# A change to a kernel

A Trainium2 kernel in raw Bass. Each change is traced through the code before it is run; then its result is given, and at the end why.

## The inputs

From the reference program:

~~~python
D_MODEL = 1024
BATCH = 1
SEQ = 256
DEPTH = 1
MEM_LEN = 256
RMS_EPS = 1e-6
SB_HEADS = 16
SB_HEAD_DIM = 64
SB_WIDTH = SB_HEADS * SB_HEAD_DIM
SB_BLOCK = 128
SSM_EXPAND = 2
SSM_INNER = SSM_EXPAND * D_MODEL
SSM_HEAD_DIM = 64
SSM_HEADS = SSM_INNER // SSM_HEAD_DIM
SSM_GROUPS = 4
SSM_STATE = 128
SSM_CONV = 4
SSM_CHUNK = 128
SSM_CONV_DIM = SSM_INNER + 2 * SSM_GROUPS * SSM_STATE
XA_HEADS = 4
XA_HEAD_DIM = D_MODEL // XA_HEADS
FFN_HIDDEN = ((8 * D_MODEL + 767) // 768) * 256
IN_SIZES = (SB_WIDTH, SB_WIDTH, SB_WIDTH, SSM_INNER, SSM_CONV_DIM, SSM_HEADS, D_MODEL, D_MODEL)
IN_WIDTH = 3 * SB_WIDTH + SSM_INNER + SSM_CONV_DIM + SSM_HEADS + 2 * D_MODEL
DEPTH_2 = 2
N_MIXERS = 3
HEAD_DIM = 64
N_MIX_HEADS = 12
MIX_WIDTH = N_MIX_HEADS * HEAD_DIM
N_MEM_HEADS = 4
MEM_WIDTH = N_MEM_HEADS * HEAD_DIM
OUT_WIDTH = MIX_WIDTH + MEM_WIDTH
Q_BLOCK = 128
MLA_Q_RANK = 256
MLA_KV_RANK = 128
MLA_NOPE_DIM = 64
MLA_ROPE_DIM = 32
MLA_V_DIM = 64
ROPE_THETA = 10000.0
def setup_inputs(seed=0):
    out = dict(first_inputs(seed))
    for name, value in second_inputs(seed + 1).items():
        if name != "x":
            out[name + "_2"] = value
    return out
def setup_inputs(seed=0):
    import zlib
    import numpy as np
    out = dict(_drawn_inputs(seed))
    spreads = {}
    factors = {'conv_b': 5.692,
     'g_ssm_norm': 3.977,
     'g_post_mix': 3.158,
     'g_pre_xa': 4.147,
     'g_mem': 2.731,
     'g_post_xa': 3.94,
     'g_pre_ffn': 3.745,
     'g_post_ffn': 5.345,
     'norm_mix_2': 3.481,
     'mem_norm_2': 8.0,
     'mem_q_gain_2': 8.0,
     'mem_k_gain_2': 8.0,
     'fox_q_gain_2': 8.0,
     'fox_k_gain_2': 8.0,
     'mla_qa_norm_2': 8.0,
     'mla_kva_norm_2': 5.242,
     'mla_q_gain_2': 8.0,
     'mla_k_gain_2': 8.0,
     'ffn_conv_b_2': 8.0}
    for name, (base, spread) in spreads.items():
        noise = np.random.default_rng([zlib.crc32(name.encode()), seed]).standard_normal(out[name].shape)
        drawn = base * np.exp(spread * noise) if base else spread * noise
        out[name] = jnp.asarray(drawn.astype(out[name].dtype))
    for name, factor in factors.items():
        out[name] = (out[name] * factor).astype(out[name].dtype)
    return out
~~~

## The kernel

This version passes the check below. Parts that the changes do not touch are left out, as marked.

~~~python
from contextlib import ExitStack
import math
import concourse.bass as bass
from concourse import mybir
F32 = mybir.dt.float32
F32R = mybir.dt.float32r
I32 = mybir.dt.int32
ALU = mybir.AluOpType
ACT = mybir.ActivationFunctionType
AX = mybir.AxisListType.X
P = 128
SEQ = 256
MT = SEQ // P
D = 1024
KD = D // P
EPS = 1e-6
# ... lines 17 to 26 left out
FFN = 2816
FT = FFN // P
# ... lines 29 to 33 left out
HEADS, HD = 12, 64
MIX = HEADS * HD
MEM_HEADS = 4
# ... lines 37 to 42 left out
Q_RANK, KV_RANK, ROPE = 256, 128, 32
# ... lines 44 to 70 left out
    def at(self, *key):
        assert key not in self.counts, (self.name, key)
        self.n += 1
        self.counts[key] = self.n * self.unit
        return self.sem, self.unit
    def by(self, *key):
        return self.sem, self.unit if self.known is None else self.known[key]
# ... lines 78 to 91 left out
        self.X = [self.X_both[:, part, :, :] for part in range(2)]
# ... lines 93 to 96 left out
        self.res = self.sb("res", [P, MT, D])
        self.ident, self.ones, self.upto, self.beyond, self.neg_from, self.neg_ones, self.strict, self.causal = (
            self.sb(name, [P, P]) for name in ("ident", "ones", "upto", "beyond", "neg_from", "neg_ones", "strict", "causal"))
        self.half_neg = self.sb("half_neg", [P, 64])
        self.cols = self.sb("cols", [P, 5 * P])
# ... lines 102 to 105 left out
        self.parts = self.sb("norm_parts", [P, 20])
# ... lines 107 to 114 left out
        self.psum_a, self.psum_b, self.psum_c = (
            self.ctx.enter_context(nc.psum_tensor(n, [P, w], F32)) for n, w in (("psum_a", 1024), ("psum_b", 1024), ("psum_c", 2048)))
# ... lines 117 to 126 left out
        self.junk_rows = self.put("junk_rows", [P, MT, D], y_lo_at + half)
        at = self.top = -(-self.top // 128) * 128
# ... lines 129 to 144 left out
        self.gain = self.put("gain", [P, D], at + 32768)
# ... lines 146 to 151 left out
        self.hid = [self.put(n, [P, 2, SEQ], o, F32R) for n, o in (("ffn_hidden_hi", at), ("ffn_hidden_lo", at + 2048))]
# ... lines 153 to 156 left out
        self.both = self.put("ffn_both", [P, 2, 2, SEQ], at + 23040)
# ... lines 158 to 177 left out
        self.k_r = self.put("mla_k_r", [P, MT, ROPE], at + 2048)
# ... lines 179 to 185 left out
        self.mem_rstd = self.put("mla_mem_rstd", [P, MT, MEM_HEADS], at + 27104)
# ... lines 187 to 211 left out
        def halves(unit, mat, col, n=512, k0=0, first=0):
            for h in range(2):
                block((unit, first + h), mat, k0 + 4 * h, 4, col, n)
        def square(unit, mat, col=0):
# ... lines 216 to 267 left out
        for layer in range(2):
# ... lines 269 to 279 left out
        self.bank = {name: (self.psum_a, self.psum_b)[j % 2] for j, (name, _) in enumerate(UNITS)}
# ... lines 281 to 284 left out
        self.before = {name: UNITS[j - 2] for j, (name, _) in enumerate(UNITS) if j >= 2}
        del self.before["fmq"], self.before["fvf"]
        self.col_of, at = {}, 0
# ... lines 288 to 301 left out
        self.rounded, self.split, self.used = new("rounded"), new("split"), new("used")
# ... lines 303 to 309 left out
        self.part_made, self.norm_part, self.post_part = new("part_made"), new("norm_part"), new("post_part")
        self.res_added, self.post_sq_act, self.post_gain_dve, self.post_sums, self.post_mean, self.post_root = (
            new(n) for n in ("res_added", "post_sq_act", "post_gain_dve", "post_sums", "post_mean", "post_root"))
# ... lines 313 to 364 left out
    for p, (key, parts) in enumerate(k.pieces):
# ... lines 366 to 377 left out
def act_split(k, n=2):
    act = k.nc.scalar
    for p in range(k.act_split_at, min(k.act_split_at + n, len(k.pieces))):
        (key, parts), s = k.pieces[p], p % SLOTS
        size = parts[0][1] * parts[0][2]
        act.wait_ge(*k.arrived[s].by(*key, parts[-1][0]))
        if p >= SLOTS:
            act.wait_ge(*k.used.by(*k.pieces[p - SLOTS][0]))
        act.activation(k.w_hi[:, s, 0:size], k.raw[:, s, 0:size], ACT.Copy).then_inc(*k.rounded.at(*key))
    k.act_split_at += n
# ... lines 388 to 390 left out
        (key, parts), s = k.pieces[p], p % SLOTS
# ... lines 392 to 398 left out
    key, parts = k.pieces[k.dve_split_at]
    n = parts[0][1] * parts[0][2]
    at = slice(n * j // of, n * (j + 1) // of)
# ... lines 402 to 408 left out
    key, parts = k.pieces[p]
# ... lines 410 to 413 left out
    key, s, at = quarter_of(k, k.act_split_at, h)
# ... lines 415 to 420 left out
def dve_split_quarter(k, h, in_one=False):
    dve = k.nc.vector
    key, s, at = quarter_of(k, k.dve_split_at, h)
    dve.wait_ge(*(k.rounded.by(*key) if in_one else k.rounded_part.by(*key, h)))
    dve.tensor_tensor(k.w_lo[:, s, at], k.raw[:, s, at], k.w_hi[:, s, at].bitcast(F32), ALU.subtract).then_inc(
        *(k.split.at(*key) if h == QUARTERS - 1 else k.split_part.at(*key, h)))
    k.dve_split_at += h == QUARTERS - 1
def three(k, out_ap, l, r, start, stop):
    pe = k.nc.tensor
    pe.matmul(out_ap, l[0], r[0], start=start, stop=False, skip_group_check=True)
    pe.matmul(out_ap, l[0], r[1], start=False, stop=False, skip_group_check=True)
    return pe.matmul(out_ap, l[1], r[0], start=False, stop=stop, skip_group_check=True)
def piece_of(k, key, nk, n):
    s = k.place[key] % SLOTS
    return [w[:, s, 0:nk * n].rearrange("p (k n) -> p k n", n=n) for w in (k.w_hi, k.w_lo)]
def pe_bank(k, unit):
    pe = k.nc.tensor
    before, engines = k.before.get(unit, ("", ""))
# ... lines 439 to 443 left out
    pe, ps = k.nc.tensor, k.bank[unit]
# ... lines 445 to 457 left out
    pe, ps = k.nc.tensor, k.bank[unit]
# ... lines 459 to 471 left out
def pe_natural_half(k, ps, key, act_in, n, half, after=None):
# ... lines 473 to 476 left out
        kk = half * 4 + kt
# ... lines 478 to 486 left out
def act_copy_out(k, unit, dst, scale=1.0):
    act, ps = k.nc.scalar, k.bank[unit]
    act.wait_ge(*k.used.by(unit, 1))
    act.activation(dst, tiles_of(ps[:, 0:512], dst.shape[1]), ACT.Copy, scale=scale).then_inc(*k.out_act.at(unit))
def dve_copy_out(k, unit, dst, scale=1.0):
    dve, ps = k.nc.vector, k.bank[unit]
# ... lines 493 to 495 left out
    at = 8 + 4 * which
    k.nc.scalar.activation(k.junk_rows[:, 0, :], src[:, 0, :], ACT.Square, accum_out=k.squares[:, at:at + 1]).then_inc(*k.norm_sq_act.at(tag))
def dve_norm_sums(k, tag, src, which=0):
    dve, at = k.nc.vector, 8 + 4 * which
    dve.scalar_tensor_tensor(out=k.junk_rows[:, 1, :], in0=src[:, 1, :], scalar=1.0, in1=src[:, 1, :], op0=ALU.mult, op1=ALU.mult,
                             accum_out=k.squares[:, at + 1:at + 2]).then_inc(*k.norm_sq_dve.at(tag))
    sums = k.squares[:, at:at + 2]
# ... lines 503 to 506 left out
    pool, at = k.nc.gpsimd, 8 + 4 * which
# ... lines 508 to 510 left out
    dve, at = k.nc.vector, 8 + 4 * which
# ... lines 512 to 514 left out
    act, at = k.nc.scalar, 8 + 4 * which
    act.wait_ge(*k.norm_root.by(tag))
    act.activation(k.normed_rows[:, 0, :], src[:, 0, :], ACT.Copy, scale=k.squares[:, at + 2:at + 3]).then_inc(*k.scaled_act.at(tag))
def quarter(k, j):
    return k.psum_c[:, 512 * (j % 4):512 * (j % 4) + SEQ]
def pe_turn(k, tag, tiles=range(KD)):
# ... lines 521 to 525 left out
        ps = quarter(k, j)
# ... lines 527 to 534 left out
        ps = quarter(k, j)
# ... lines 536 to 539 left out
def act_turn(k, tag, dst, gain, kd=KD, k_to=0, quarters=False, split_after=None):
    act = k.nc.scalar
    for j in range(kd):
        act.wait_ge(*k.turned.by(tag, j))
        act.activation(dst[0][:, k_to + j, :], quarter(k, j), ACT.Copy,
                       scale=k.cols[:, gain + j:gain + j + 1]).then_inc(*k.hi_made.at(tag, j))
        if j == split_after:
            act_split(k, 1)
        if quarters and j < 2 * QUARTERS - 1:
            act_split_quarter(k, (j + 1) % QUARTERS)
def dve_turn(k, tag, dst, gain, kd=KD, k_to=0, quarters=False, splits={}):
    dve = k.nc.vector
    for j in range(kd):
        if quarters:
            dve_split_quarter(k, j % QUARTERS)
        dve.wait_ge(*k.hi_made.by(tag, j))
        dve.scalar_tensor_tensor(out=dst[1][:, k_to + j, :], in0=quarter(k, j), scalar=k.cols[:, gain + j:gain + j + 1],
                                 in1=dst[0][:, k_to + j, :].bitcast(F32), op0=ALU.mult, op1=ALU.subtract).then_inc(*k.lo_made.at(tag, j))
        if j in splits:
            dve_split_quarter(k, splits[j], True)
def part(c):
    return slice(512 * c, 512 * c + 512)
def act_norm_parts(k, tag, ready):
    for m, c in PARTS:
        k.nc.scalar.wait_ge(*ready(m, c))
        k.nc.scalar.activation(k.junk_rows[:, m, part(c)], k.res[:, m, part(c)], ACT.Square,
                               accum_out=k.parts[:, 2 * m + c:2 * m + c + 1]).then_inc(*k.norm_sq_act.at(tag, m, c))
def dve_norm_means(k, tag):
    dve, x = k.nc.vector, k.parts
    for m in range(MT):
        dve.wait_ge(*k.norm_sq_act.by(tag, m, 0))
        dve.tensor_scalar(x[:, 4 + m:5 + m], x[:, 2 * m:2 * m + 1], 1.0 / D, EPS, ALU.mult, ALU.add).then_inc(*k.norm_part.at(tag, m))
        dve.wait_ge(*k.norm_part.by(tag, m))
        dve.wait_ge(*k.norm_sq_act.by(tag, m, 1))
        dve.scalar_tensor_tensor(out=x[:, 6 + m:7 + m], in0=x[:, 2 * m + 1:2 * m + 2], scalar=1.0 / D, in1=x[:, 4 + m:5 + m], op0=ALU.mult,
                                 op1=ALU.add).then_inc(*k.norm_mean.at(tag, m))
def act_first_squares(k):
    act = k.nc.scalar
    for m in range(MT):
        act.wait_ge(*k.x_in[m, 0].by("x"))
        act.activation(k.junk_rows[:, m, part(0)], k.res[:, m, part(0)], ACT.Square,
                       accum_out=k.parts[:, 2 * m:2 * m + 1]).then_inc(*k.norm_sq_act.at("mix", m, 0))
def dve_first_norm(k):
    dve, x = k.nc.vector, k.parts
    def squares(m):
        rows = k.res[:, m, part(1)]
        dve.wait_ge(*k.x_in[m, 1].by("x"))
        dve.scalar_tensor_tensor(out=k.junk_rows[:, m, part(1)], in0=rows, scalar=1.0, in1=rows, op0=ALU.mult, op1=ALU.mult,
                                 accum_out=x[:, 2 * m + 1:2 * m + 2]).then_inc(*k.norm_sq_dve.at("mix", m))
# ... lines 589 to 605 left out
def pool_norm_roots(k, tag):
    pool = k.nc.gpsimd
    for m in range(MT):
        pool.wait_ge(*k.norm_mean.by(tag, m))
        pool.tensor_tensor(k.parts[:, 8 + m:9 + m], k.parts[:, 6 + m:7 + m], k.half_neg[:, 0:1], ALU.pow).then_inc(*k.norm_root.at(tag, m))
def dve_norm_second(k, tag):
    dve = k.nc.vector
    dve.wait_ge(*k.norm_root.by(tag, 1))
    for c in range(2):
        dve.tensor_scalar(k.normed_rows[:, 1, part(c)], k.res[:, 1, part(c)], k.parts[:, 9:10], None, ALU.mult).then_inc(
            *k.scaled_dve.at(tag, 1, c))
def act_norm_first(k, tag):
    act = k.nc.scalar
    act.wait_ge(*k.norm_root.by(tag, 0))
    for c in range(2):
        act.activation(k.normed_rows[:, 0, part(c)], k.res[:, 0, part(c)], ACT.Copy, scale=k.parts[:, 8:9]).then_inc(
            *k.scaled_act.at(tag, 0, c))
# ... lines 623 to 626 left out
def pe_warm(k, ps, n):
    for _ in range(n):
        k.nc.tensor.matmul(ps[:, 0:P], k.ident[:], k.ident[:], start=True, stop=True)
# ... lines 630 to 632 left out
        mm = pe.transpose(quarter(k, j)[:, m * P:(m + 1) * P], k.normed_rows[:, m, j * P:(j + 1) * P], k.ident[:])
        if m:
            mm.then_inc(*k.turned.at(tag, j))
def pe_turn_parts(k, tag):
    pe = k.nc.tensor
    pe.wait_ge(*k.scaled_act.by(tag, 0, 0))
    pe_turn_rows(k, tag, 0)
    pe.wait_ge(*k.scaled_dve.by(tag, 1, 0))
    pe_turn_rows(k, tag, 1)
def pe_turn_late(k, tag, kk):
    pe = k.nc.tensor
    if kk == 0:
        pe.wait_ge(*k.scaled_act.by(*((tag, 1, 1) if tag == "mix" else (tag, 0, 1))))
        if tag != "mix":
            pe.wait_ge(*k.scaled_dve.by(tag, 1, 1))
    for j in (4 + 2 * kk, 5 + 2 * kk):
        pe.wait_ge(*k.lo_made.by(tag, j - 4))
        for m in range(MT):
            mm = pe.transpose(quarter(k, j)[:, m * P:(m + 1) * P], k.normed_rows[:, m, j * P:(j + 1) * P], k.ident[:])
        mm.then_inc(*k.turned.at(tag, j))
def act_post_parts(k, tag, last):
    for m, c in PARTS:
        k.nc.scalar.wait_ge(*(k.part_made.by(tag, m, c) if (m, c) != (1, 1) else k.used.by(*last)))
        k.nc.scalar.activation(k.junk_rows[:, m, part(c)], k.psum_c[:, D * m + 512 * c:D * m + 512 * c + 512], ACT.Square,
                               accum_out=k.parts[:, 10 + 2 * m + c:11 + 2 * m + c]).then_inc(*k.post_sq_act.at(tag, m, c))
# ... lines 658 to 690 left out
def act_cross_post(k, m, c):
    act = k.nc.scalar
    act.wait_ge(*(k.part_made.by("xo", 0, 1) if (m, c) == (0, 1) else k.used.by(f"xo{c}", 1)))
    act.activation(k.junk_rows[:, m, part(c)], cross_bank(k, m, c), ACT.Square,
                   accum_out=k.parts[:, 10 + 2 * m + c:11 + 2 * m + c]).then_inc(*k.post_sq_act.at("xo", m, c))
# ... lines 696 to 727 left out
def dve_add_parts(k, key, last):
    dve = k.nc.vector
    for m, c in PARTS:
        dve.wait_ge(*(k.part_made.by(*key, m, c) if (m, c) != (1, 1) else k.used.by(*last)))
        r = k.res[:, m, part(c)]
        dve.tensor_tensor(r, k.psum_c[:, D * m + 512 * c:D * m + 512 * c + 512], r, ALU.add).then_inc(*k.res_added.at(*key, m, c))
# ... lines 734 to 738 left out
    act.activation(ps[1], ps[1], ACT.Square, accum_out=sums[1]).then_inc(*k.out_act.at(unit))
# ... lines 740 to 790 left out
        for at in range(0, P, ROPE):
# ... lines 792 to 815 left out
        mm = pe.transpose(ps[:, j * P:j * P + n], k.stage[0:n, j, :], k.ident[0:n, 0:n])
# ... lines 817 to 835 left out
        mm = pe.matmul(z[:, b, SEQ:384], k.k_t[r, j, P:SEQ], k.q_t[r, j, P:SEQ], start=False, stop=False, skip_group_check=True)
# ... lines 837 to 844 left out
        mm = pe.matmul(z[:, b, SEQ:384], k.neg_from[:], L[:, SEQ:384], start=False, stop=True, skip_group_check=True)
# ... lines 846 to 923 left out
    pe, ps = k.nc.tensor, k.bank["att0"]
# ... lines 925 to 985 left out
    act, ps = k.nc.scalar, k.bank[f"ga{c}"]
# ... lines 987 to 996 left out
    act, ps = k.nc.scalar, k.bank[unit]
# ... lines 998 to 1002 left out
    dve, ps = k.nc.vector, k.bank[unit]
# ... lines 1004 to 1014 left out
    pe, ps = k.nc.tensor, k.bank["dt"]
# ... lines 1016 to 1028 left out
        mm = pe.transpose(dt_turn_bank(k)[:, SSM_HEADS * m:SSM_HEADS * (m + 1)], dt_rows(k)[:, m * P:(m + 1) * P],
                          k.ident[0:SSM_HEADS, 0:SSM_HEADS])
# ... lines 1031 to 1041 left out
    dve, ps = k.nc.vector, k.bank["dt"]
# ... lines 1043 to 1060 left out
    at = k.col_of[name] + tap * (XBC // P) + j
    return k.cols[:, at:at + 1]
def act_conv_first(k, unit, u, tile):
    act, ps = k.nc.scalar, k.bank[unit]
    act.wait_ge(*k.used.by(unit, 1))
    for j in range(4):
        t = act.activation(k.conv[:, u, j, :], ps[:, j * SEQ:(j + 1) * SEQ], ACT.Identity,
                           scale=conv_col(k, "conv_w", 3, tile + j), bias=conv_col(k, "conv_b", 0, tile + j))
# ... lines 1069 to 1076 left out
    dve, ps = k.nc.vector, k.bank[unit]
# ... lines 1078 to 1132 left out
        ps = k.bank[unit]
# ... lines 1134 to 1177 left out
        mm = pe.matmul(cb[:, P * c:P * c + P], k.b_t[:, g, P * c:P * c + P], k.c_t[:, g, P * c:P * c + P], start=c == 0, stop=True,
                       skip_group_check=True)
# ... lines 1180 to 1278 left out
        at = 512 * c + (4 * q + h) * SSM_HD
        mm = pe.matmul(k.psum_c[:, at:at + SSM_HD], k.rows[:, g % 2, 2 * c + q, h, :], k.xc[:, g % 2, c, 4 * q + h, :],
                       start=q == 0 and h == 0, stop=True, skip_group_check=True)
# ... lines 1282 to 1428 left out
def act_z_squares(k, g):
# ... lines 1430 to 1433 left out
    for m in range(MT):
        act.activation(k.gated[:, u, m, :], k.y_n[:, m, g * GW:(g + 1) * GW], ACT.Square,
                       accum_out=k.small[:, 8 * u + m:8 * u + m + 1]).then_inc(*k.z_sq.at(g, m))
def dve_z_mean(k, g):
    dve, u = k.nc.vector, g % 2
    sums = k.small[:, 8 * u:8 * u + 2]
# ... lines 1440 to 1462 left out
    at = k.col_of["g_ssm_norm"] + g * 4 + j
# ... lines 1464 to 1468 left out
        (hi, _), src, gain = z_part(k, g, j)
        act.activation(hi, src, ACT.Copy, scale=gain).then_inc(*k.z_hi.at(g, j))
def dve_z_turn(k, g):
    dve = k.nc.vector
    for bank in range(2):
# ... lines 1474 to 1491 left out
def dve_ssm_merge(k, c):
# ... lines 1493 to 1495 left out
    for j in range(2):
        tiles = slice(4 * c + 2 * j, 4 * c + 2 * j + 2)
# ... lines 1498 to 1504 left out
def act_ssm_merge(k, c):
    act = k.nc.scalar
    for j in range(2):
        tiles = slice(4 * c + 2 * j, 4 * c + 2 * j + 2)
# ... lines 1509 to 1512 left out
    ang, kk, red, posf = (k.rot[:, j, :, :] for j in range(4))
# ... lines 1514 to 1528 left out
        for part in two_pi:
# ... lines 1530 to 1558 left out
def act_exp(k, i, b, prob, peak, total, causal):
    act, sc = k.nc.scalar, score_of(k, b)
    act.wait_ge(*k.peak_in.by(i, b))
    for m, (lo, hi) in enumerate(row_parts(causal)):
        act.activation(prob[:, b, lo:hi], sc[:, lo:hi], ACT.Exp, bias=peak[:, b, m:m + 1],
                       accum_out=total[:, b, m:m + 1]).then_inc(*k.exped.at(i, b, m))
# ... lines 1565 to 1600 left out
def pe_cross_scores(k, i):
# ... lines 1602 to 1605 left out
    for b in range(2):
        tiles = range(4 * i + 2 * b, 4 * i + 2 * b + 2)
# ... lines 1608 to 1695 left out
def dve_cross_out(k, i):
    dve, key = k.nc.vector, ("xa", i)
    for b in range(2):
        (hi, lo), o = cross_out(k, i, b)
        dve.wait_ge(*k.o_hi.by(key, b))
        dve.tensor_tensor(lo, o, hi.bitcast(F32), ALU.subtract).then_inc(*k.o_lo.at(key, b))
def ffn_ps(k, h):
    return (k.psum_a, k.psum_b)[h % 2]
def pe_gate_up_first(k, ps, w, after):
    pe = k.nc.tensor
    pe.wait_ge(*k.hi_made.by(after, 0))
# ... lines 1707 to 1710 left out
    pe.wait_ge(*k.lo_made.by(after, 0))
# ... lines 1712 to 1715 left out
def pe_gate_up(k, tag, h, after=None):
    pe, ps, key = k.nc.tensor, ffn_ps(k, h), (tag, "gu", h)
    pe.wait_ge(*k.split.by(*key))
    w = piece_of(k, key, KD, SEQ)
    if h >= 2:
        pe.wait_ge(*k.ffn_both.by(tag, h - 2, 1))
    if after:
        pe_gate_up_first(k, ps, w, after)
    for kt in range(1 if after else 0, KD):
        if after:
            pe.wait_ge(*k.lo_made.by(after, kt))
# ... lines 1727 to 1732 left out
        if after and kt == 1:
            pe_turn_late(k, after, 1)
    mm.then_inc(*k.used.at(*key))
def pe_down(k, tag, h):
    pe, u, key = k.nc.tensor, h % 2, (tag, "dn", h)
    pe.wait_ge(*k.split.by(*key))
    w = [x[:, 0, :] for x in piece_of(k, key, 1, D)]
    pe.wait_ge(*k.ffn_lo.by(tag, h))
    for m in range(MT):
        for n in range(2):
            mm = three(k, k.psum_c[:, D * m + 512 * n:D * m + 512 * n + 512], [x[:, u, m * P:(m + 1) * P] for x in k.hid],
                       [x[:, 512 * n:512 * n + 512] for x in w], h == 0, True)
# ... lines 1745 to 1750 stand in the diff
def act_hidden(k, tag, h, layer):
    act, u = k.nc.scalar, h % 2
    if h >= 2:
        act.wait_ge(*k.ffn_h.by(tag, h - 2))
    if layer is None:
        act.wait_ge(*k.ffn_both.by(tag, h, 0))
        act.activation(k.pre[:, u, 0, :], k.both[:, u, 0, :], ACT.Silu).then_inc(*k.ffn_pre.at(tag, h, 0))
        return
    for j in range(2):
        act.wait_ge(*k.ffn_both.by(tag, h, j))
        act.activation(k.pre[:, u, j, :], k.both[:, u, j, :], ACT.Identity, scale=ffn_col(k, "ffn_conv_w_2", layer, 2, j, h),
# ... lines 1762 to 1764 left out
def dve_hidden(k, tag, h, layer):
# ... lines 1766 to 1768 left out
    for j in range(2):
        dve.tensor_reduce(k.both[:, u, j, :], ps[:, 512 * j:512 * j + 512].rearrange("p (n t) -> p t n", n=2), AX,
                          ALU.add).then_inc(*k.ffn_both.at(tag, h, j))
# ... lines 1772 to 1774 left out
    if layer is None:
        dve.wait_ge(*k.ffn_both.by(tag, h, 1))
# ... lines 1777 to 1793 left out
    dve.tensor_tensor(k.hid[1][:, u, :], k.h32[:, u, :], k.hid[0][:, u, :].bitcast(F32), ALU.subtract).then_inc(*k.ffn_lo.at(tag, h))
def pool_hidden(k, tag, h):
    pool, u = k.nc.gpsimd, h % 2
    pool.wait_ge(*k.ffn_h.by(tag, h))
    if h >= 2:
        pool.wait_ge(*k.used.by(tag, "dn", h - 2))
    pool.tensor_copy(k.hid[0][:, u, :], k.h32[:, u, :]).then_inc(*k.ffn_hi.at(tag, h))
def pe_ffn(k, tag, norm):
    pe = k.nc.tensor
    pe_gate_up(k, tag, 0, norm)
    for h in range(1, FT):
        if tag == "ffn" and h == 6:
            pe.wait_ge(*k.k_mem_in.by())
        pe_gate_up(k, tag, h)
        if tag == "ffn" and h == 5:
            pe.wait_ge(*k.ffn_both.by(tag, 4, 1))
# ... lines 1810 to 1816 stand in the diff
    act.preload_act_table_set("silu_and_others")
    for h in range(FT):
        if layer is None and h == 2:
            act_memory_norm(k)
        act_split(k, 2 if h else 1)
# ... lines 1822 to 1824 left out
def dve_ffn(k, tag, layer):
# ... lines 1826 to 1828 left out
    for h in range(FT):
# ... lines 1830 to 1843 left out
def act_head_sums(k, key, squares, x):
    for m in range(MT):
        k.nc.scalar.activation(squares(m), x(m), ACT.Square).then_inc(*k.head_sq.at(key, m))
def dve_head_sums(k, key, sums, squares):
    dve = k.nc.vector
    for m in range(MT):
        dve.wait_ge(*k.head_sq.by(key, m))
        dve.tensor_reduce(sums[:, m, :], squares(m), AX, ALU.add).then_inc(*k.head_sum.at(key, m))
def dve_head_mean(k, key, sums, dim):
    k.nc.vector.tensor_scalar(sums, sums, 1.0 / dim, EPS, ALU.mult, ALU.add).then_inc(*k.head_mean.at(key))
def pool_head_root(k, key, sums):
    pool, n = k.nc.gpsimd, sums.shape[2]
    pool.wait_ge(*k.head_mean.by(key))
    pool.tensor_tensor(sums, sums, k.half_neg[:, 0:MT * n].rearrange("p (m h) -> p m h", m=MT), ALU.pow).then_inc(*k.head_root.at(key))
def dve_out(k, layer):
    dve = k.nc.vector
    for m, c in PARTS:
        dve.wait_ge(*(k.used.by("out", layer, c, 0) if m else k.part_made.by("out", layer, m, c)))
# ... lines 1862 to 1934 left out
def dve_fox_sums(k, unit):
    dve = k.nc.vector
    _, n, at = fox_rows(k, unit)
    sums = k.fox_rstd[:, :, at, 0:n // HD]
# ... lines 1939 to 1944 left out
def pool_fox_rows(k, unit):
    pool = k.nc.gpsimd
    dst, n, at = fox_rows(k, unit)
    sums = k.fox_rstd[:, :, at, 0:n // HD]
# ... lines 1949 to 2088 left out
def act_fox_exp(k, n):
# ... lines 2090 to 2092 left out
    for b in range(2):
        act.wait_ge(*k.peak_in.by(x.key, b, 1))
        for m, (lo, hi) in enumerate(x.parts):
            act.activation(x.prob[:, b, lo:hi], x.score[b][:, lo:hi], ACT.Exp, bias=k.fpeak[:, x.u, b, m:m + 1],
                           accum_out=k.ftotal[:, x.u, b, m:m + 1]).then_inc(*k.exped.at(x.key, b, m))
# ... lines 2098 to 2192 left out
def take(stream, n):
    for _ in range(n):
        next(stream)
# ... lines 2196 to 2414 left out
def act_lat_squares(k):
    act, ps, sums = k.nc.scalar, k.bank["mla0"], k.squares[:, 0:4]
    act.wait_ge(*k.used.by("mla0", 1))
    for j, (at, n) in enumerate(((0, Q_RANK), (Q_RANK, KV_RANK))):
        for m in range(MT):
            t = act.activation(lat_squares(k, m, at, n), ps[:, 512 * m + at:512 * m + at + n], ACT.Square,
# ... lines 2421 to 2434 stand in the diff
    pool.wait_ge(*k.lat_mean.by())
    pool.tensor_tensor(k.squares[:, 4:8], k.squares[:, 0:4], k.half_neg[:, 0:4], ALU.pow).then_inc(*k.lat_root.at())
def act_lat_scale(k):
    act, ps, root = k.nc.scalar, k.bank["mla0"], k.squares[:, 4:8]
    act.wait_ge(*k.lat_root.by())
    for j, (at, n) in enumerate(((0, Q_RANK), (Q_RANK, KV_RANK))):
        t = act.activation(k.lat_rows[:, 0, at:at + n], ps[:, at:at + n], ACT.Copy, scale=root[:, 2 * j:2 * j + 1])
# ... lines 2442 to 2450 left out
def pe_lat_turn(k):
# ... lines 2452 to 2454 left out
    for j in range(3):
        for m in range(MT):
            mm = pe.transpose(lat_turn_bank(k, j)[:, P * m:P * m + P], k.lat_rows[:, m, j * P:(j + 1) * P], k.ident[:])
        mm.then_inc(*k.turned.at("lat", j))
def act_lat_hi(k, j):
    act, gain = k.nc.scalar, k.col_of["mla_qa_norm_2"] + j
    act.wait_ge(*k.turned.by("lat", j))
    act.activation(k.Y[0][:, KD + j, :], lat_turn_bank(k, j), ACT.Copy, scale=k.cols[:, gain:gain + 1]).then_inc(
        *k.hi_made.at("lat", j))
def dve_lat_lo(k, j):
    dve, gain = k.nc.vector, k.col_of["mla_qa_norm_2"] + j
    dve.wait_ge(*k.hi_made.by("lat", j))
    dve.scalar_tensor_tensor(out=k.Y[1][:, KD + j, :], in0=lat_turn_bank(k, j), scalar=k.cols[:, gain:gain + 1],
                             in1=k.Y[0][:, KD + j, :].bitcast(F32), op0=ALU.mult, op1=ALU.subtract).then_inc(*k.lo_made.at("lat", j))
# ... lines 2469 to 2528 left out
def dve_up_queries(k, g):
    dve, sums = k.nc.vector, k.mla_rstd[:, 0, g, :, :]
# ... lines 2531 to 2534 left out
    dve.tensor_scalar(sums, sums, 1.0 / QK, EPS, ALU.mult, ALU.add).then_inc(*k.head_mean.at("mla_q", g))
def dve_up_means(k, g):
    dve, sums = k.nc.vector, k.mla_rstd[:, 1, g, :, :]
    dve.wait_ge(*k.head_sq.by("mla_k", g))
    dve.tensor_reduce(sums, k.lat_sq_rows[:, :, 4 * QK:4 * QK + SEQ].rearrange("p m (h d) -> p m h d", d=HD), AX, ALU.add).then_inc(
        *k.head_sum.at("mla_k", g))
def dve_up_key_means(k, g):
    dve, sums = k.nc.vector, k.mla_rstd[:, 1, g, :, :]
    dve.wait_ge(*k.head_sum.by("mla_k", g))
    dve.wait_ge(*k.extra_in.by(1))
    dve.tensor_tensor(sums, sums, k.extra[:, :].unsqueeze(2).to_broadcast([P, MT, 4]), ALU.add).then_inc(*k.head_sum.at("mla_k", g, "all"))
    dve.wait_ge(*k.head_sum.by("mla_k", g, "all"))
    dve.tensor_scalar(sums, sums, 1.0 / QK, EPS, ALU.mult, ALU.add).then_inc(*k.head_mean.at("mla_k", g))
def pool_up_root(k, what, g):
    pool, sums = k.nc.gpsimd, k.mla_rstd[:, ("q", "k").index(what), g, :, :]
    pool.wait_ge(*k.head_mean.by(f"mla_{what}", g))
    pool.tensor_tensor(sums, sums, k.half_neg[:, 0:4 * MT].rearrange("p (m h) -> p m h", m=MT), ALU.pow).then_inc(
        *k.head_root.at(f"mla_{what}", g))
def dve_up_keys(k, g):
# ... lines 2554 to 2556 left out
    dve.tensor_tensor(k.k_nope[:, :, g, :].rearrange("p m (h d) -> p m h d", d=HD), up_keys(k)[:, :, :, 0:HD],
                      k.mla_rstd[:, 1, g, :, :].unsqueeze(3).to_broadcast([P, MT, 4, HD]), ALU.mult).then_inc(*k.up_dve.at("k", g))
def pool_rope_keys(k, g):
    pool = k.nc.gpsimd
    pool.wait_ge(*k.head_root.by("mla_k", g))
    pool.wait_ge(*k.rope_step.by("k", "turned"))
    for m in range(MT):
        shared = k.k_r[:, m, :].unsqueeze(1).unsqueeze(1).to_broadcast([P, 2, 2, ROPE])
        root = k.mla_rstd[:, 1, g, m, :].rearrange("p (j b) -> p j b", j=2).unsqueeze(3).to_broadcast([P, 2, 2, ROPE])
        t = pool.tensor_tensor(rope_tiles(k.k_rope[:, :, g, :], m, 0, ROPE), shared, root, ALU.mult)
    t.then_inc(*k.k_rope_in.at(g))
def act_lat_memory(k):
    act, ps = k.nc.scalar, k.psum_b
    act.wait_ge(*k.used.by("mla1", 0))
    rows = ps[:, :].rearrange("p (m n) -> p m n", m=MT)[:, :, 0:MEM_W]
    act.activation(k.mem_q[:, :, :], rows, ACT.Copy).then_inc(*k.head_copy_act.at("mla1"))
    act.activation(k.lat_sq_rows[:, :, 4 * QK:4 * QK + MEM_W], rows, ACT.Square).then_inc(*k.out_act.at("mla1"))
def dve_lat_memory(k):
    dve = k.nc.vector
    dve.wait_ge(*k.out_act.by("mla1"))
# ... lines 2577 to 2583 stand in the diff
        self.n, self.i, self.u, self.memory = n, i, n % 2, i >= HEADS // 2
        self.key = ("mla", n)
        self.before = ("mla", n - 1)
        if self.memory:
            j = i - HEADS // 2
# ... lines 2589 to 2591 left out
            self.gain = k.head_cols[:, 14:15]
            self.root = k.mem_rstd[:, :, 2 * j:2 * j + 2]
# ... lines 2594 to 2609 left out
def pe_lat_rope(k, g):
# ... lines 2611 to 2613 left out
    before = ("mla", 2 * g + 1)
    pe.wait_ge(*k.qk_in.by(before))
    if g:
        pe.wait_ge(*k.qk_in_v.by(before))
# ... lines 2618 to 2620 left out
    mm.then_inc(*k.qk_turned.at("mla", "rope", g))
def act_lat_rope(k, g):
    act = k.nc.scalar
    act.wait_ge(*k.qk_turned.by("mla", "rope", g))
    act.activation(k.lat_rope_t[:, g % 2, 0, :], fox_turn_bank(k)[:, 0:SEQ], ACT.Copy, scale=k.head_cols[:, 13:14]).then_inc(
# ... lines 2626 to 2693 left out
def act_lat_exp(k, n):
# ... lines 2695 to 2697 left out
    for b in range(2):
        act.wait_ge(*k.peak_in.by(x.key, b))
        for m, (lo, hi) in enumerate(x.parts):
            act.activation(x.prob[:, b, lo:hi], x.score[b][:, lo:hi], ACT.Exp, bias=k.fpeak[:, x.u, b, m:m + 1], scale=x.root[:, m, b:b + 1],
                           accum_out=k.ftotal[:, x.u, b, m:m + 1]).then_inc(*k.exped.at(x.key, b, m))
def mla_products(k):
# ... lines 2704 to 2707 left out
    for g in range(3):
# ... lines 2709 to 2712 left out
        for kk in range(2):
            if g == 0:
                pe.wait_ge(*k.lo_made.by("lat", 1))
# ... lines 2716 to 2723 left out
        else:
            pe.wait_ge(*k.out_act.by("mla1"))
            pe.wait_ge(*k.lo_made.by("lat", 2))
# ... lines 2727 to 2731 left out
def lat_out(k, c, half, by_rows=False):
# ... lines 2733 to 2738 left out
    pe.wait_ge(*k.split.by(*key))
    w = piece_of(k, key, 4, 512)
    turns = range(4) if half else range(4, PAIRS)
    for n in turns:
        i = FOX_ORDER[n]
        pe.wait_ge(*k.o_lo.by(("mla", n)))
        for m in range(MT):
            mm = three(k, ps[:, 512 * m:512 * m + 512], [y[:, i, m * P:(m + 1) * P] for y in k.Y], [x[:, i % 4, :] for x in w], n == 0,
# ... lines 2747 to 2752 left out
def pe_lat_attend(k, n):
    pe_fox_turn_prob(k, n, LatPair)
    if n < PAIRS - 1:
        pe_lat_turn_pair(k, n + 1)
    pe_fox_weigh(k, n, LatPair)
    if n < PAIRS - 1:
# ... lines 2759 to 2767 stand in the diff
    pe_lat_turn_pair(k, 0)
    pe_lat_scores(k, 0)
    take(p, 3)
    pe_lat_attend(k, 0)
    take(p, 3)
# ... lines 2773 to 2801 left out
    k.nc.tensor.wait_ge(*k.o_lo.by(("mla", 7)))
# ... lines 2803 to 2951 left out
def tensor_program(k):
    pe, A, B = k.nc.tensor, k.psum_a, k.psum_b
# ... lines 2954 to 3011 left out
    for half in range(2):
        tiles = natural_tiles(k, k.bank["vx0"], ("vx0", half), k.Y, 512, 4 * half, 4, 0, KD)
# ... lines 3014 to 3026 left out
        pe.wait_ge(*k.post_gain_dve.by("xo", m, 0))
    take(natural_tiles(k, k.bank["kv2"], ("kv2", 0), k.Y, MEM_W, 0, KD, 0, KD, after="mem2"), KD)
    pe_turn_parts(k, "pre_ffn")
    pe.wait_ge(*k.out_act.by("kv2", 0))
    pe.wait_ge(*k.out_dve.by("kv2", 0))
# ... lines 3032 to 3039 stand in the diff
        pe_ffn(k, f"ffn{layer}", f"ffn{layer}")
def scalar_program(k):
    act, col = k.nc.scalar, k.col_of
    sq = k.squares
    load_rows(k, act, k.first_rows, *NAMES[0])
# ... lines 3045 to 3049 left out
    act_turn(k, "mix", k.X, col["g_pre_mix"], quarters=True)
    for name, dst, scale in (("q", k.q_t, SB_DIM ** -0.5), ("k", k.k_t, 1.0)):
# ... lines 3052 to 3109 left out
    act.wait_ge(*k.res_added.by("mix", 0))
# ... lines 3111 to 3128 left out
    act_turn(k, "mem2", k.Y, col["mem_norm_2"])
# ... lines 3130 to 3134 left out
    act_norm_parts(k, "pre_ffn", lambda m, c: k.res_added.by("xo", m, c))
    act_norm_first(k, "pre_ffn")
    act_memory(k, 0)
    act_turn(k, "pre_ffn", k.X, col["g_pre_ffn"])
    act_ffn(k, "ffn", None)
    act_split(k, 1)
# ... lines 3141 to 3149 stand in the diff
        act_norm_parts(k, f"ffn{layer}", lambda m, c: k.res_added.by("out", layer, m, c))
# ... lines 3151 to 3158 stand in the diff
    act.wait_ge(*k.stored.by(MT - 1, 1))
def vector_program(k):
    dve, col = k.nc.vector, k.col_of
    dve_columns(k, "first", [(0, 8)], k.psum_b)
    dve_first_norm(k)
    dve.wait_ge(*k.cols_in.by("first"))
    dve_turn(k, "mix", k.X, col["g_pre_mix"], quarters=True)
    for name, dst, scale in (("q", k.q_t, SB_DIM ** -0.5), ("k", k.k_t, 1.0)):
        for c in range(2):
            dve_split(k)
            dve_copy_out(k, f"{name}{c}", dst[:, 4 * c + 2:4 * c + 4, :], scale)
# ... lines 3170 to 3227 left out
    dve.wait_ge(*k.res_added.by("mix", 1))
# ... lines 3229 to 3246 left out
    dve_turn(k, "mem2", k.Y, col["mem_norm_2"])
    dve.wait_ge(*k.gain_in.by("xo"))
    dve_cross_post(k, 1)
    dve_norm_means(k, "pre_ffn")
    dve_norm_second(k, "pre_ffn")
    dve_memory(k, 0)
    dve_turn(k, "pre_ffn", k.X, col["g_pre_ffn"])
    dve_ffn(k, "ffn", None)
    dve.wait_ge(*k.gain_in.by("ffn"))
    dve_post_parts(k, "ffn", k.ffn_out, k.ffn_gain)
# ... lines 3257 to 3264 stand in the diff
        dve_out(k, layer)
        dve_norm_means(k, f"ffn{layer}")
# ... lines 3267 to 3276 stand in the diff
    gpsimd_ssd(k)
    pool.wait_ge(*k.z_turned.by(3))
    pool.dma_start(k.mem[:, :, :], ins["mem"][0].rearrange("(m p) d -> p m d", p=P)).then_inc(*k.mem_in.at("mem"))
    pool.dma_start(k.gain[:, :], ins["g_post_mix"][0].partition_broadcast(P)).then_inc(*k.gain_in.at("mix"))
    pool_norm(k, "mem", 1)
# ... lines 3282 to 3285 left out
    pool.dma_start(k.gain[:, :], ins["g_post_xa"][0].partition_broadcast(P)).then_inc(*k.gain_in.at("xo"))
    pool_norm(k, "mem2", 1)
    pool_post_roots(k, "xo")
    pool_norm_roots(k, "pre_ffn")
    pool.wait_ge(*k.turned.by("mem2", KD - 1))
    pool.dma_start(k.ffn_gain[:, :], ins["g_post_ffn"][0].partition_broadcast(P)).then_inc(*k.gain_in.at("ffn"))
    pool_ffn(k, "ffn")
    pool_post_roots(k, "ffn")
    pool_norm_roots(k, "fox")
# ... lines 3295 to 3301 stand in the diff
_OUTS = [((1, SEQ, D), "float32")]
def kernel(**inputs):
    import numpy as _np
    import concourse.bacc as _bacc
# ... lines 3306 to 3322 left out
~~~

## The check

Each version is built for the chip and then run in the instruction-level simulator with its race detector on. The run must end, and the outputs must be finite and agree with the reference within bounds. A version can fail by a data race, a semaphore race, a deadlock, NaN or inf, wrong values, a read of memory that it has not written, or a refusal by the build. The simulator fills memory that was never written with NaN and refuses most reads of bytes that still belong to an earlier tile. The race detector takes semaphore waits and drains, with what follows from them, as order. Queue order serves between TensorE's matmuls and transposes, except in the row-tile case below; on another engine it does not order a compute instruction's write after an earlier compute instruction's read, whatever the distance. It also counts as data races, when nothing orders them, two engines on one PSUM bank and 32-partition quadrant, reads included; two matmuls from different row tiles of one tiling mode into one bank and quadrant; and two Pool instructions in which different Q7 cores both read or both write the same 16 partitions, the cores being counted from each operand's start partition. A wait on an engine's compute instruction covers its earlier compute instructions. Most reads of SBUF or PSUM bytes last written under another tensor's name are refused, padding included.

## Change 1, to the kernel above

~~~diff
--- before.py
+++ after.py
@@ -1745,6 +1745,85 @@
             if h == FT - 1 and (m, n) != (1, 1):
                 mm.then_inc(*k.part_made.at(tag, m, n))
     mm.then_inc(*k.used.at(*key))
+LATE_PARTS = [(m, c) for c in range(2) for m in range(MT)]
+def pe_down_by_columns(k, tag, h):
+    pe, u, key = k.nc.tensor, h % 2, (tag, "dn", h)
+    pe.wait_ge(*k.split.by(*key))
+    w = [x[:, 0, :] for x in piece_of(k, key, 1, D)]
+    pe.wait_ge(*k.ffn_lo.by(tag, h))
+    for m, n in LATE_PARTS:
+        if (m, n) == (1, 1):
+            pe_turn_raw(k, "mla", range(4))
+        mm = three(k, k.psum_c[:, D * m + 512 * n:D * m + 512 * n + 512], [x[:, u, m * P:(m + 1) * P] for x in k.hid],
+                   [x[:, 512 * n:512 * n + 512] for x in w], False, True)
+        if (m, n) != (1, 1):
+            mm.then_inc(*k.part_made.at(tag, m, n))
+    mm.then_inc(*k.used.at(*key))
+def raw_tile(k, j):
+    return k.psum_b[:, SEQ * j:SEQ * (j + 1)] if j < 4 else quarter(k, j)
+def pe_turn_raw(k, tag, tiles):
+    pe = k.nc.tensor
+    pe.wait_ge(*k.res_added.by("ffn0", 1, 0 if 0 in tiles else 1))
+    if 0 in tiles:
+        pe.wait_ge(*k.ffn_both.by("ffn0", FT - 1, 1))
+    for j in tiles:
+        for m in range(MT):
+            mm = pe.transpose(raw_tile(k, j)[:, m * P:(m + 1) * P], k.res[:, m, j * P:(j + 1) * P], k.ident[:])
+        mm.then_inc(*k.turned.at(tag, j))
+def act_raw_hi(k, tag, gain, tiles):
+    act = k.nc.scalar
+    for j in tiles:
+        act.wait_ge(*k.turned.by(tag, j))
+        act.activation(k.X[0][:, j, :], raw_tile(k, j), ACT.Copy, scale=k.cols[:, gain + j:gain + j + 1]).then_inc(*k.hi_made.at(tag, j))
+def act_raw_squares(k, tag, before):
+    act = k.nc.scalar
+    for m, c in LATE_PARTS:
+        act.wait_ge(*k.res_added.by(before, m, c))
+        act.activation(k.junk_rows[:, m, part(c)], k.res[:, m, part(c)], ACT.Square,
+                       accum_out=k.parts[:, 2 * m + c:2 * m + c + 1]).then_inc(*k.norm_sq_act.at(tag, m, c))
+def dve_raw_lo(k, tag, gain, j):
+    dve = k.nc.vector
+    dve.wait_ge(*k.hi_made.by(tag, j))
+    dve.scalar_tensor_tensor(out=k.X[1][:, j, :], in0=raw_tile(k, j), scalar=k.cols[:, gain + j:gain + j + 1],
+                             in1=k.X[0][:, j, :].bitcast(F32), op0=ALU.mult, op1=ALU.subtract).then_inc(*k.lo_made.at(tag, j))
+def dve_raw_part(k, m, c):
+    dve, r = k.nc.vector, k.res[:, m, part(c)]
+    dve.wait_ge(*(k.part_made.by("ffn0", m, c) if (m, c) != (1, 1) else k.used.by("ffn0", "dn", FT - 1)))
+    dve.tensor_tensor(r, k.psum_c[:, D * m + 512 * c:D * m + 512 * c + 512], r, ALU.add).then_inc(*k.res_added.at("ffn0", m, c))
+def dve_raw_norm(k, tag):
+    dve, x = k.nc.vector, k.parts
+    dve.wait_ge(*k.norm_sq_act.by(tag, 1, 1))
+    dve.tensor_tensor(x[:, 4:6], x[:, 0:4].rearrange("p (m c) -> p m c", c=2)[:, :, 0], x[:, 0:4].rearrange("p (m c) -> p m c", c=2)[:, :, 1],
+                      ALU.add).then_inc(*k.norm_part.at(tag))
+    dve.wait_ge(*k.norm_part.by(tag))
+    dve.tensor_scalar(x[:, 6:8], x[:, 4:6], 1.0 / D, EPS, ALU.mult, ALU.add).then_inc(*k.norm_mean.at(tag))
+    dve.wait_ge(*k.norm_mean.by(tag))
+    dve.tensor_scalar(x[:, 4:6], x[:, 6:8], EPS, None, ALU.mult).then_inc(*k.norm_part.at(tag, "eps"))
+def dve_enter_latent(k, gain):
+    dve_raw_part(k, 0, 0)
+    dve_raw_part(k, 1, 0)
+    dve_raw_part(k, 0, 1)
+    dve_raw_lo(k, "mla", gain, 0)
+    dve_split_quarter(k, 1, True)
+    dve_raw_lo(k, "mla", gain, 1)
+    dve_raw_part(k, 1, 1)
+    dve_split_quarter(k, 2, True)
+    dve_raw_lo(k, "mla", gain, 2)
+    dve_split_quarter(k, 3, True)
+    dve_raw_lo(k, "mla", gain, 3)
+    for j in range(4, KD):
+        dve_raw_lo(k, "mla", gain, j)
+        dve_split_quarter(k, j - 4, True)
+    dve_raw_norm(k, "mla")
+def act_enter_latent(k, gain):
+    act_raw_hi(k, "mla", gain, range(4))
+    act_raw_squares(k, "mla", "ffn0")
+    act_split(k, 1)
+    act_raw_hi(k, "mla", gain, range(4, KD))
+def pool_raw_root(k, tag):
+    pool = k.nc.gpsimd
+    pool.wait_ge(*k.norm_mean.by(tag))
+    pool.tensor_tensor(k.parts[:, 8:10], k.parts[:, 6:8], k.half_neg[:, 0:2], ALU.pow).then_inc(*k.norm_root.at(tag))
 def ffn_col(k, name, layer, tap, j, h):
     at = k.col_of[name] + (layer * 6 + tap * 2 + j if name == "ffn_conv_w_2" else layer * 2 + j) * FT + h
     return k.cols[:, at:at + 1]
@@ -1810,7 +1889,7 @@
             pe_memory_keys(k)
         if h < FT - 2:
             pe_down(k, tag, h - 1)
-    for h in range(FT - 3, FT):
+    for h in range(FT - 3, FT - (tag == "ffn0")):
         pe_down(k, tag, h)
 def act_ffn(k, tag, layer):
     act = k.nc.scalar
@@ -2421,14 +2500,17 @@
                                accum_out=sums[:, 2 * j + m:2 * j + m + 1])
     t.then_inc(*k.lat_sq.at())
     at = Q_RANK + KV_RANK
+    act.wait_ge(*k.norm_root.by("mla"))
     for m in range(MT):
-        t = act.activation(k.k_r[:, m, :], ps[:, 512 * m + at:512 * m + at + ROPE], ACT.Copy)
+        t = act.activation(k.k_r[:, m, :], ps[:, 512 * m + at:512 * m + at + ROPE], ACT.Copy, scale=k.parts[:, 8 + m:9 + m])
     t.then_inc(*k.k_r_in.at())
 def dve_lat_mean(k):
     dve, sums = k.nc.vector, k.squares[:, 0:4]
     dve.wait_ge(*k.lat_sq.by())
+    dve.wait_ge(*k.norm_part.by("mla", "eps"))
     for j, n in enumerate((Q_RANK, KV_RANK)):
-        t = dve.tensor_scalar(sums[:, 2 * j:2 * j + 2], sums[:, 2 * j:2 * j + 2], 1.0 / n, EPS, ALU.mult, ALU.add)
+        t = dve.scalar_tensor_tensor(out=sums[:, 2 * j:2 * j + 2], in0=sums[:, 2 * j:2 * j + 2], scalar=1.0 / n, in1=k.parts[:, 4:6],
+                                     op0=ALU.mult, op1=ALU.add)
     t.then_inc(*k.lat_mean.at())
 def pool_lat_root(k):
     pool = k.nc.gpsimd
@@ -2577,7 +2659,9 @@
     dve.tensor_reduce(k.mem_rstd[:, :, :], k.lat_sq_rows[:, :, 4 * QK:4 * QK + MEM_W].rearrange("p m (h d) -> p m h d", d=HD), AX,
                       ALU.add).then_inc(*k.head_sum.at("mla_mem"))
     dve.wait_ge(*k.head_sum.by("mla_mem"))
-    dve_head_mean(k, "mla_mem", k.mem_rstd[:, :, :], HD)
+    dve.scalar_tensor_tensor(out=k.mem_rstd[:, :, :], in0=k.mem_rstd[:, :, :], scalar=1.0 / HD,
+                             in1=k.parts[:, 4:6].unsqueeze(2).to_broadcast([P, MT, MEM_HEADS]), op0=ALU.mult,
+                             op1=ALU.add).then_inc(*k.head_mean.at("mla_mem"))
 class LatPair:
     def __init__(self, k, n):
         i = FOX_ORDER[n]
@@ -2759,9 +2843,9 @@
         pe_lat_scores(k, n + 1)
 def pe_mla(k):
     p = mla_products(k)
-    for kk in range(2):
-        take(p, 1)
-        pe_turn_late(k, "mla", kk)
+    k.nc.tensor.wait_ge(*k.ffn_both.by("ffn0", FT - 2, 1))
+    take(p, 2)
+    pe_turn_raw(k, "mla", range(4, KD))
     take(p, 6)
     take(p, 8)
     pe_lat_turn(k)
@@ -3032,8 +3116,11 @@
     pe_ffn(k, "ffn", "pre_ffn")
     take(natural_tiles(k, k.bank["kv2_values"], ("kv2", 1), k.Y, MEM_W, 0, KD, 0, KD), KD)
     for layer, (mixer, tag) in enumerate(((pe_fox, "fox"), (pe_mla, "mla"))):
-        pe_warm(k, A, 10 if layer else 2)
-        pe_turn_parts(k, tag)
+        if layer == 0:
+            pe_warm(k, A, 2)
+            pe_turn_parts(k, tag)
+        else:
+            pe_down_by_columns(k, "ffn0", FT - 1)
         mixer(k)
         pe_warm(k, k.psum_c, 10)
         pe_turn_parts(k, f"ffn{layer}")
@@ -3141,9 +3228,11 @@
     act_post_parts(k, "ffn", ("ffn", "dn", FT - 1))
     act_norm_parts(k, "fox", lambda m, c: k.res_added.by("ffn", m, c))
     for layer, (mixer, tag) in enumerate(((act_fox, "fox"), (act_mla, "mla"))):
-        act_norm_first(k, tag)
-        act_turn(k, tag, k.X, col["norm_mix_2"] + KD * layer, split_after=3 if layer else None)
-        if layer == 0:
+        if layer:
+            act_enter_latent(k, col["norm_mix_2"] + KD)
+        else:
+            act_norm_first(k, tag)
+            act_turn(k, tag, k.X, col["norm_mix_2"])
             act_memory(k, 1)
             act_split(k, 1)
         mixer(k)
@@ -3151,8 +3240,6 @@
         act_norm_first(k, f"ffn{layer}")
         act_turn(k, f"ffn{layer}", k.X, col["norm_ffn_2"] + KD * layer)
         act_ffn(k, f"ffn{layer}", layer)
-        if layer == 0:
-            act_norm_parts(k, "mla", lambda m, c: k.res_added.by("ffn0", m, c))
     for m, c in PARTS:
         act.wait_ge(*k.res_added.by("ffn1", m, c))
         act.dma_start(k.out[0, m * P:(m + 1) * P, part(c)], k.res[:, m, part(c)]).then_inc(*k.stored.at(m, c))
@@ -3257,8 +3344,10 @@
     dve_norm_means(k, "fox")
     dve_norm_second(k, "fox")
     for layer, (mixer, tag) in enumerate(((dve_fox, "fox"), (dve_mla, "mla"))):
-        dve_turn(k, tag, k.X, col["norm_mix_2"] + KD * layer, splits=({2: 1, 4: 2, 6: 3}, {0: 1, 1: 2, 2: 3, 4: 0, 5: 1, 6: 2, 7: 3})[layer])
-        if layer == 0:
+        if layer:
+            dve_enter_latent(k, col["norm_mix_2"] + KD)
+        else:
+            dve_turn(k, tag, k.X, col["norm_mix_2"], splits={2: 1, 4: 2, 6: 3})
             dve_memory(k, 1)
             dve_split(k, 1)
         mixer(k)
@@ -3267,10 +3356,8 @@
         dve_norm_second(k, f"ffn{layer}")
         dve_turn(k, f"ffn{layer}", k.X, col["norm_ffn_2"] + KD * layer)
         dve_ffn(k, f"ffn{layer}", layer)
-        dve_add_parts(k, (f"ffn{layer}",), (f"ffn{layer}", "dn", FT - 1))
-        if layer == 0:
-            dve_norm_means(k, "mla")
-            dve_norm_second(k, "mla")
+        if layer:
+            dve_add_parts(k, (f"ffn{layer}",), (f"ffn{layer}", "dn", FT - 1))
 def gpsimd_program(k):
     pool, ins = k.nc.gpsimd, k.ins
     gpsimd_constants(k)
@@ -3295,7 +3382,7 @@
     pool_fox(k)
     pool_norm_roots(k, "ffn0")
     pool_ffn(k, "ffn0")
-    pool_norm_roots(k, "mla")
+    pool_raw_root(k, "mla")
     pool_mla(k)
     pool_norm_roots(k, "ffn1")
     pool_ffn(k, "ffn1")
~~~

### Trace

1. Hunks in order.
 - New helpers: `pe_down_by_columns` (psum_c banks in column order), `raw_tile` and `pe_turn_raw` (transposes of `k.res` into psum_b for j<4, psum_c for j>=4), `act_raw_hi`, `act_raw_squares`, `dve_raw_lo`, `dve_raw_part`, `dve_raw_norm`, `dve_enter_latent`, `act_enter_latent`, `pool_raw_root`. They touch `parts[0:10]`, X, `turned`, `hi_made`, `lo_made`, `res_added`, `norm_*`.
 - `pe_ffn`: the last down product of ffn0 moves out.
 - Latent: `k_r` is scaled by `parts[8+m]`; the `lat_mean` and `mla_mem` epsilons come from `parts[4:6]`.
 - `pe_mla`: `pe_turn_late` is replaced by a wait and `pe_turn_raw(4..7)`.
 - PE, ACT, DVE and Pool programs: the layer 1 entry is replaced, and the old ffn0 add and the mla norm calls are removed.

2. Algebra. Does leaving the row scale out of X keep the values? With s = mean square + EPS, the normal row is raw times s^-1/2. Then the latent norm is raw / sqrt(mean(raw²) + EPS·s). `x[:, 6:8]` holds s, and `tensor_scalar(x[:, 4:6], x[:, 6:8], EPS, ...)` makes EPS·s. `dve_lat_mean` adds it with `scalar=1.0 / n`, and the memory heads do so with 1/HD. `k_r` has no latent norm and gets `scale=k.parts[:, 8 + m:9 + m]`, s^-1/2 from the `pow` with `half_neg`. The formulas agree.

3. `parts` ordering. Column 2m+c holds the squares of (m, c), and `rearrange("p (m c) ...")` sums c=0 and c=1. The sum waits for `norm_sq_act.by(tag, 1, 1)`, the last of LATE_PARTS on ACT, so it covers the earlier three. The overwrite of 4:6 follows a wait on `norm_mean`, which covers the read of 4:6. Pool writes 8:10 after `norm_mean`, which lies behind the ffn0 squares and thus behind the earlier scale reads. Readers wait for `norm_root` and `norm_part "eps"`. This closes.

4. The last down product, h = 21, u = 1. Order: (0,0) to psum_c bank 0, (1,0) to bank 2, (0,1) to bank 1, then turns 0..3, then (1,1) to bank 3. `start` is False, as `h == 0` would give. DVE adds (0,0), (1,0), (0,1) after each `part_made`, each in a bank PE has left. `res_added(1, 0)` then lets PE transpose res columns 0..511, finished in both row halves. That closes.

5. Does the cycle of waits hang? PE needs `res_added(ffn0,1,0)`, which DVE gives before any `dve_raw_lo`. DVE then waits `hi_made 0`, ACT waits `turned 0`, and PE gives it. DVE's quarters 1..3 belong to the piece whose quarters 1..3 the old table `{0: 1, 1: 2, 2: 3, ...}` handled before the ACT split at j=3, so its rounding is earlier. The (1,1) add waits `used("ffn0","dn",21)`; PE reaches that after the four turns, none of which waits on DVE past (1,0). ACT's squares need `res_added(1,1)`, given by DVE before its lo 2. ACT has by then all four `turned`. Then `act_split(1)` feeds the quarters 0..3 of the next piece. No cycle shows in the printed lines.

6. psum_b entry. FT-1 = 21 is odd, so `ffn_ps` gives psum_b; `pe.wait_ge(*k.ffn_both.by("ffn0", FT - 1, 1))` orders the last reduce before the transposes. Entry is safe.

7. What happens inside psum_b? It is [P, 1024] fp32, two 2 KiB banks. `raw_tile` gives `k.psum_b[:, SEQ * j:SEQ * (j + 1)]` for j<4:
 - j=0: columns 0..255, bank 0
 - j=1: 256..511, bank 0
 - j=2: 512..767, bank 1
 - j=3: 768..1023, bank 1

 The older `quarter` uses a step of 512, one bank per tile. Here two tiles share a bank. The PSUM page of the Trainium skill says that two engines in the same bank and quadrant collide even at disjoint columns, and that guards must go by bank.

8. Running j=0 and j=1. PE transposes m=0, m=1 of tile 0 and increments `turned(mla,0)`, then at once transposes tile 1 into the same bank with no wait; both waits of `pe_turn_raw` stand before the loop. ACT waits only `k.turned.by(tag, 0)` and reads columns 0..255 of that bank over 128 partitions. Does anything order PE's tile 1 writes against ACT's tile 0 read? PE waits nothing from ACT inside the loop, and ACT's wait names j=0, not j=1. They are unordered: PE write and ACT read, same bank, all quadrants.

9. Second pair in that bank. DVE's `dve_raw_lo(0)` waits `hi_made 0` and reads tile 0. ACT, after finishing j=0, waits only `turned 1` and reads tile 1. Nothing orders DVE's tile 0 read with ACT's tile 1 read. Reads against reads count in the check. The same holds for tiles 2 and 3 in bank 1. DVE performs `dve_split_quarter` between lo 0 and lo 1, which does not order ACT.

10. Tiles 4..7 use psum_c one bank each. `res_added(ffn0,1,1)` is DVE's last add and covers all its psum_c reads. ACT reads j after `turned`, DVE after `hi_made`. Those close. The products written over psum_a wait `ffn_both(20,1)`, h = 20 being psum_a. The lines of `mla_products` that guard psum_b's reuse are partly left out.

11. Operand legality: DVE's `scalar_tensor_tensor` takes one PSUM input; its other input, X, is in SBUF. The Pool `pow` stays in SBUF. The transposes write fp32 from fp32. Nothing here invites a refusal.

12. Weighing. The arithmetic, the `parts` chain and the waits hold up. The fault is that a pair of raw tiles shares one PSUM bank while PE, ACT and DVE work on neighbouring tiles with only per-tile semaphores. The pairs are unordered on every schedule, and PE's tile 1 write follows tile 0 immediately, so real overlap is likely as well. The forecast is a PSUM bank conflict reported as a data race, first between PE's tile 1 transpose and ACT's read of tile 0.

Verdict before the run: it fails with a data race (chance of passing: 5 in 100).

### Result

The version failed with a data race.

~~~text
PsumBankConflict: PSUM bank conflict (core 0): Activation READ(psum_b) and the earlier PE WRITE(psum_b) both use PSUM bank 2, partitions 0-31, and nothing orders them: the earlier instruction is PE instruction #5981 and engine Activation is only synchronized with PE instructions through #5979.
Prior Instruction I-12889 :  PE Matmult out=[dt.float32@psum_b_set+384:[[1024, 128], [1, 128]]] in=[dt.float32@ident_56_set:[[128, 128], [1, 128]], dt.float32@res_55_set+1152:[[2048, 128], [1, 128]]] start_tensor_calc=True stop_tensor_calc=True is_transpose=True tile_size=(128, 128) tile_position=(0, 0)  update:S[turned]++1
Current Instruction I-2137 : ACT Activation wait:S[turned]>=57 out=[dt.float32r@x_52_set:[[4096, 128], [1, 256]]] in=[dt.float32@psum_b_set:[[1024, 128], [1, 256]], 0, dt.float32@cols_65_set+40:[[640, 128], [1, 1]], 0] func=ActivationFunctionType.Copy  update:S[hi_made]++1
~~~

## Trying a fix

Steps 8 and 9 found it. The matmult at `psum_b_set+384` is tile 1, row half 1 (#5981). The Activation reads tile 0 in physical bank 2, and its `turned>=57` covers PE only through #5979. Waits must go by bank, for ACT and for DVE.

~~~diff
--- before.py
+++ after.py
@@ -1774,5 +1774,5 @@
     act = k.nc.scalar
     for j in tiles:
-        act.wait_ge(*k.turned.by(tag, j))
+        act.wait_ge(*k.turned.by(tag, j | 1 if j < 4 else j))
         act.activation(k.X[0][:, j, :], raw_tile(k, j), ACT.Copy, scale=k.cols[:, gain + j:gain + j + 1]).then_inc(*k.hi_made.at(tag, j))
 def act_raw_squares(k, tag, before):
@@ -1784,5 +1784,5 @@
 def dve_raw_lo(k, tag, gain, j):
     dve = k.nc.vector
-    dve.wait_ge(*k.hi_made.by(tag, j))
+    dve.wait_ge(*k.hi_made.by(tag, j | 1 if j < 4 else j))
     dve.scalar_tensor_tensor(out=k.X[1][:, j, :], in0=raw_tile(k, j), scalar=k.cols[:, gain + j:gain + j + 1],
                              in1=k.X[0][:, j, :].bitcast(F32), op0=ALU.mult, op1=ALU.subtract).then_inc(*k.lo_made.at(tag, j))
~~~

ACT now enters a `psum_b` bank only after PE has turned both of its tiles, and DVE only after ACT has read both. PE turns 0 to 3 and ACT reads 0 to 3 without waiting for any `lo_made`, so the later counts add no cycle. No increment changes. The remaining risk is a second fault behind this one, in left-out lines of `mla_products` or in the guards of `parts` and `k_r`. Chance of passing: 80 in 100.

The patched version passed the check.

The run confirms that the bank-wide waits order all three engines on `psum_b`; the patched version was not run on a chip. The patch cures the fault, and DVE's half mends the second pair, which no message named and no run tested alone. It gives up overlap inside a bank only: PE on one bank may still overlap ACT on the other. Tiles 4 to 7 needed nothing.

## Why change 1 failed

The deciding rule is the check's: two engines on one PSUM bank and quadrant need an order, reads included, whatever the columns. Before the change, `quarter` gave each tile in flight a bank of its own, and `pe_turn_late` waited for `lo_made` of tile `j - 4` before it reused one.

The PSUM page of the Trainium skill says that a TensorE write and a ScalarE read overlapping in time on one bank and quadrant raise a hardware error and can return wrong data, disjoint columns included. A chip would be harmed whenever the two overlap (not run).

The trace in hindsight. The forecast was right. Steps 7 and 8 decided it, and the message names step 8's pair.

Step 9's second fault, DVE's read of tile 0 against ACT's read of tile 1, is real by the code but not in the message. Step 5 used the old `splits` table for quarter bookkeeping whose defining lines are partly left out, and step 10 left the guards in `mla_products` open. The patched version's pass supports the scale algebra of step 2, the `parts` chain and the absence of a deadlock, as far as the simulator shows.

To carry over. When a change packs transpose tiles into PSUM with per-tile semaphores, compute each tile's bank from its start and width: two tiles that share a 2 KiB bank and a 32-partition quadrant need an order between the engine using one and a different engine using the other, reads included, even at disjoint columns.
